# A change to a kernel

A Trainium2 kernel in Tile. Each change is traced through the code before it is run; then its result is given, and at the end why.

## The inputs

From the reference program:

~~~python
D_MODEL = 2048
BATCH = 1
SEQ = 512
DEPTH = 1
HEAD_DIM = 128
FOX_HEADS = 8
RET_HEADS = 8
FOX_WIDTH = FOX_HEADS * HEAD_DIM
RET_WIDTH = RET_HEADS * HEAD_DIM
N_BRANCH = 2
Q_BLOCK = 128
RET_CHUNK = 128
N_GROUPS = 4
EXPERTS_PER_GROUP = 8
N_EXPERTS = N_GROUPS * EXPERTS_PER_GROUP
TOP_K = 2
D_EXPERT = 512
EXPERT_BLOCK = 128
ROPE_BASE = 10000.0
EPS = 1e-6
IN_WIDTH = 3 * FOX_WIDTH + FOX_HEADS + 4 * RET_WIDTH + N_BRANCH * D_MODEL
kernel_name = 'fox_retnet_hier_moe_block'
_drawn_inputs = setup_inputs
def setup_inputs(seed: int = 0) -> dict:
    key = jax.random.key(seed)
    ks = jax.random.split(key, 20)
    f32 = jnp.float32
    nrm = lambda k, shape, scale: jax.random.normal(k, shape, f32) * scale
    x = jax.random.normal(ks[0], (BATCH, SEQ, D_MODEL), f32)
    offsets = jax.random.randint(ks[1], (BATCH, 1), 0, 1024, dtype=jnp.int32)
    positions = offsets + jnp.arange(SEQ, dtype=jnp.int32)[None, :]
    return {
        'x': x,
        'positions': positions,
        'norm_mix_w': 1.0 + nrm(ks[2], (DEPTH, D_MODEL), 0.02),
        'w_in': nrm(ks[3], (DEPTH, D_MODEL, IN_WIDTH), D_MODEL ** -0.5),
        'fox_b_f': 2.0 + nrm(ks[4], (DEPTH, FOX_HEADS), 0.1),
        'ret_gn_w': 1.0 + nrm(ks[5], (DEPTH, RET_WIDTH), 0.02),
        'w_branch': nrm(ks[6], (DEPTH, N_BRANCH, FOX_WIDTH, D_MODEL), FOX_WIDTH ** -0.5),
        'b_gate': nrm(ks[7], (DEPTH, N_BRANCH, D_MODEL), 0.01),
        'w_out': nrm(ks[8], (DEPTH, D_MODEL, D_MODEL), D_MODEL ** -0.5),
        'norm_ffn_w': 1.0 + nrm(ks[9], (DEPTH, D_MODEL), 0.02),
        'w_router_group': nrm(ks[10], (DEPTH, D_MODEL, N_GROUPS), D_MODEL ** -0.5),
        'b_router_group': nrm(ks[11], (DEPTH, N_GROUPS), 0.01),
        'w_router_expert': nrm(ks[12], (DEPTH, D_MODEL, N_EXPERTS), D_MODEL ** -0.5),
        'b_router_expert': nrm(ks[13], (DEPTH, N_EXPERTS), 0.01),
        'w1': nrm(ks[14], (DEPTH, N_EXPERTS, D_MODEL, D_EXPERT), D_MODEL ** -0.5),
        'w3': nrm(ks[15], (DEPTH, N_EXPERTS, D_MODEL, D_EXPERT), D_MODEL ** -0.5),
        'w2': nrm(ks[16], (DEPTH, N_EXPERTS, D_EXPERT, D_MODEL), D_EXPERT ** -0.5),
        'norm_final_w': 1.0 + nrm(ks[17], (D_MODEL,), 0.02),
    }
def setup_inputs(seed=0):
    import zlib
    import numpy as np
    out = dict(_drawn_inputs(seed))
    spreads = {}
    factors = {'ret_gn_w': 4.189,
     'b_gate': 8.0,
     'b_router_group': 22.255,
     'b_router_expert': 4.861,
     'norm_final_w': 7.997,
     'fox_b_f': 3.283,
     'norm_ffn_w': 3.441}
    for name, (base, spread) in spreads.items():
        noise = np.random.default_rng([zlib.crc32(name.encode()), seed]).standard_normal(out[name].shape)
        drawn = base * np.exp(spread * noise) if base else spread * noise
        out[name] = jnp.asarray(drawn.astype(out[name].dtype))
    for name, factor in factors.items():
        out[name] = (out[name] * factor).astype(out[name].dtype)
    return out
~~~

## The kernel

This version passes the check below. Parts that the changes do not touch are left out, as marked.

~~~python
# ... lines 1 to 3 stand in the diff
import concourse.tile as tile
from concourse import mybir
from concourse.bass import ds, IndirectOffsetOnAxis
from concourse.masks import make_identity
from concourse._compat import with_exitstack
F32 = mybir.dt.float32
F32R = mybir.dt.float32r
BF = mybir.dt.bfloat16
I32 = mybir.dt.int32
AF = mybir.ActivationFunctionType
OP = mybir.AluOpType
AX = mybir.AxisListType
PSUM = bass.MemoryType.PSUM
DRAM = bass.MemoryType.DRAM
P = 128
D = 2048
T = 512
NT = T // P
KT = D // P
H = 8
NG = 4
EPG = 8
NE = 32
DE = 512
SLOTS = 64
# ... lines 29 to 32 left out
def units_a():
# ... lines 34 to 42 left out
    for j in range(KT):
        u += [("g0", j, 0), ("g1", j, 0)]
    u += [("br", j, 0) for j in range(KT)]
# ... lines 46 to 48 left out
class Stream:
    def __init__(self, tc, raw, split):
        self.tc, self.nc, self.raw, self.split = tc, tc.nc, raw, split
        self.src, self.cur, self.half = None, None, 2
    def first(self, src):
        self.cur, self.half = self.raw.tile([P, 2, 2048], F32, name="wraw"), 0
        self.src = src
    def unit(self, src_of=None, after=None, whole=False):
        nc = self.nc
        if self.half == 2:
            self.cur, self.half = self.raw.tile([P, 2, 2048], F32, name="wraw"), 0
            nc.sync.dma_start(self.cur, src_of())
        w = self.cur[:, self.half, :]
# ... lines 62 to 69 stand in the diff
                nc.scalar.copy(hi, w)
                nc.vector.tensor_sub(lo, w, hi.bitcast(F32))
            self.half += 1
            return hi, lo
        if self.src is not None:
            n = 512 if self.half == 0 else 2048
        for q in range(2048 // n):
            c = slice(q * n, (q + 1) * n)
            if self.src is not None:
                nc.sync.dma_start(w[:, c], self.src[:, self.half, c])
                if n < 2048:
                    self.fill(q)
            nc.scalar.copy(hi[:, c], w[:, c])
            nc.vector.tensor_sub(lo[:, c], w[:, c], hi[:, c].bitcast(F32))
        self.half += 1
        if self.half == 2:
            self.src = None
        return hi, lo
def bcast_rows(src, off, n):
    return bass.AP(tensor=src.tensor, offset=src.offset + off, ap=[[0, P], [1, n]])
def rsqrt(nc, pool, v, n):
# ... lines 91 to 93 left out
    nc.vector.tensor_scalar(w.bitcast(I32), t.bitcast(I32), -1.0, float(0x5F3759DF),
                            op0=OP.mult, op1=OP.add)
    for _ in range(3):
        if n == 1:
            nc.vector.scalar_tensor_tensor(t, w, v, w, op0=OP.mult, op1=OP.mult)
# ... lines 99 to 101 left out
        nc.vector.tensor_scalar(t, t, -0.5, 1.5, op0=OP.mult, op1=OP.add)
# ... lines 103 to 105 left out
def hybrid_block(ctx, tc, a, out):
    nc = tc.nc
    order = units_a()
    pool = lambda name, bufs=1, **k: tc.tile_pool(name=name, bufs=bufs, **k)
    hold = lambda name, bufs=1, **k: ctx.enter_context(pool(name, bufs, **k))
    def b3(ap, *shape):
        return ap.to_broadcast([P] + list(shape))
    ctx.enter_context(tc.manual_schedule(engines={mybir.EngineType.SP}))
# ... lines 114 to 116 left out
    raw = hold("raw", 2)
    split = hold("split", 2)
    stream = Stream(tc, raw, split)
    pos = [0]
    def unit(kind, i, g=0, after=None):
        assert order[pos[0]] == (kind, i, g), (order[pos[0]], kind, i, g)
        k = pos[0]
        pos[0] += 1
        if k == 0:
            stream.first(a["wA"][0].rearrange("p (u n) -> p u n", u=2))
        return stream.unit(lambda: a["wA"][k // 2].rearrange("p (u n) -> p u n", u=2), after)
    nmw = consts.tile([P, KT], F32, name="nmw")
    nc.sync.dma_start(nmw, a["norm_mix_w"])
    ident = consts.tile([P, P], F32, name="ident")
    make_identity(nc, ident)
    nfw = consts.tile([P, KT], F32, name="nfw")
    nc.gpsimd.dma_start(nfw, a["norm_ffn_w"])
    NR = NG + NE
    gates_d = [[dram.tile([P, T], F32, name=f"gate{n}_{j}") for j in range(KT)] for n in range(2)]
    c_d = dram.tile([H, T], F32, name="c_d")
    ybuf = dram.tile([2 * T, D], F32, name="ybuf")
    scL = ExitStack()
    xin = scL.enter_context(pool("xload", 3, side="right"))
    scO = ExitStack()
    vp = scO.enter_context(pool("v", 8, reuse_waits="tile"))
    scX = ExitStack()
    xp = scX.enter_context(pool("xn", 1))
    xh = xp.tile([P, KT, T], F32R, name="xh")
    xl = xp.tile([P, KT, T], F32R, name="xl")
    scP = ExitStack()
    pj = scP.enter_context(pool("pj", 4, space=PSUM))
    psS = scP.enter_context(pool("psS", 2, space=PSUM))
    psT = scP.enter_context(pool("psT", 2, space=PSUM))
    scT = ExitStack()
    ca = scT.enter_context(pool("ca", 1, reuse_waits="tile"))
    at = scT.enter_context(pool("at", 2, reuse_waits="tile"))
    def work(name, shape=(P, T), dtype=F32):
        return at.tile(list(shape), dtype, name=name, tag="work", bufs=6)
# ... lines 155 to 157 left out
    def load_x(g, part=None):
# ... lines 159 to 161 left out
        parts = range(4) if part is None else (part,)
        nc.sync.dma_start(xt[:, parts[0]:parts[-1] + 1], a["xT"][:, 4 * g + parts[0]:4 * g + parts[-1] + 1])
        for kk in parts:
            k = 4 * g + kk
            nc.scalar.activation(xh[:, k], xt[:, kk], AF.Copy, scale=nmw[:, k:k + 1])
            nc.vector.scalar_tensor_tensor(xl[:, k], xt[:, kk], nmw[:, k:k + 1], xh[:, k].bitcast(F32),
                                           op0=OP.mult, op1=OP.subtract)
    stream.fill = lambda q: load_x(0, q)
    def inv_rms():
        ss = small.tile([P, NT], F32, name="ss4")
        for t in range(NT):
            xt = xin.tile([P, D], F32, name="xt")
            nc.sync.dma_start(xt, a["x"][t * P:(t + 1) * P])
            nc.scalar.activation(xt, xt, AF.Square, accum_out=ss[:, t:t + 1])
        nc.vector.tensor_scalar(ss, ss, 1.0 / D, EPS, op0=OP.mult, op1=OP.add)
        nc.vector.tensor_copy(rcol, rsqrt(nc, small, ss, NT))
        rr = psT.tile([P, NT, P], F32, name="pt")
        for t in range(NT):
            nc.tensor.matmul(rr[:, t], rcol[:, t:t + 1].to_broadcast([P, P]), ident, start=True, stop=True)
        nc.scalar.copy(rrow, rr.rearrange("p a b -> p (a b)"))
    def proj_T(kind, i):
        hi, lo = unit(kind, i)
        acc = pj.tile([P, T], F32, name="acc")
        for k in range(KT):
            wh, wl = hi[:, k * P:(k + 1) * P], lo[:, k * P:(k + 1) * P]
            nc.tensor.matmul(acc, wh, xh[:, k], start=(k == 0), stop=False)
            nc.tensor.matmul(acc, wh, xl[:, k], start=False, stop=False)
            nc.tensor.matmul(acc, wl, xh[:, k], start=False, stop=(k == KT - 1))
        return acc
    def proj_V(kind, q):
        v = [vp.tile([P, T], F32, name="v") for _ in range(NT)]
        accs = [pj.tile([P, T], F32, name="acc") for _ in range(NT)]
        for g in range(4):
            if kind == "fv" and q == 0 and g:
                load_x(g)
            hi, lo = unit(kind, q, g)
            for t in range(NT):
                for kk in range(4):
                    k = 4 * g + kk
                    s = slice(t * P, (t + 1) * P)
                    wh, wl = hi[:, kk * T:(kk + 1) * T], lo[:, kk * T:(kk + 1) * T]
                    nc.tensor.matmul(accs[t], xh[:, k, s], wh, start=(k == 0), stop=False)
                    nc.tensor.matmul(accs[t], xh[:, k, s], wl, start=False, stop=False)
                    nc.tensor.matmul(accs[t], xl[:, k, s], wh, start=False, stop=(k == KT - 1))
        if kind == "fv" and q == 0:
            inv_rms()
        for t in range(NT):
            nc.scalar.activation(v[t], accs[t], AF.Copy, scale=rcol[:, t:t + 1])
# ... lines 210 to 212 left out
    def decay():
        wf = xin.tile([P, KT, H], F32, name="wf", bufs=1)
        nc.gpsimd.dma_start(wf, a["w_f"])
        wfs = xin.tile([P, KT, 40], F32R, name="wfs", bufs=1)
        zz = work("zz", (P, KT, 24))
# ... lines 218 to 221 left out
        acc = pj.tile([P, T], F32, name="acc")
        for k in range(KT):
            nc.tensor.matmul(acc[:40], wfs[:, k], xh[:, k], start=(k == 0), stop=False)
            nc.tensor.matmul(acc[:40], wfs[:, k], xl[:, k], start=False, stop=(k == KT - 1))
# ... lines 226 to 231 left out
        nc.scalar.copy(e, acc[32:40])
        nc.vector.tensor_add(z, acc[0:H], e)
        nc.vector.tensor_mul(z, z, rrow[0:H])
        nc.vector.tensor_scalar_add(z, z, bf)
        nc.vector.scalar_tensor_tensor(e, z, -1.0, z, op0=OP.mult, op1=OP.max)
        nc.scalar.activation(e, e, AF.Exp, scale=-1.0)
# ... lines 238 to 240 left out
        nc.vector.tensor_tensor_scan(c, e, m, 0.0, op0=OP.mult, op1=OP.add)
        nc.gpsimd.dma_start(c_d, c)
        pt = psT.tile([P, 4, P], F32, name="pt")
        for t in range(NT):
            nc.tensor.transpose(pt[:, t, :H], c[:, t * P:(t + 1) * P], ident[:H, :H])
        nc.vector.tensor_copy(cq, pt[:, :, :H])
    zero = at.tile([P, P], F32, name="zero", bufs=1)
    nc.gpsimd.memset(zero, 0.0)
    def fox_head(h, v):
        acc = proj_T("fq", h)
        qT = at.tile([P, T], F32, name="qT")
        nc.vector.scalar_tensor_tensor(qT, acc, 1.0 / math.sqrt(P), rrow, op0=OP.mult, op1=OP.mult)
        acc = proj_T("fk", h)
        kT = at.tile([P, T], F32, name="kT")
        nc.vector.tensor_mul(kT, acc, rrow)
        ck = at.tile([P, T], F32, name="ck", bufs=1)
        nc.gpsimd.dma_start(ck, bcast_rows(c_d, h * T, T))
        po = psT.tile([P, 4, P], F32, name="pt")
        hs = slice((h % 4) * P, (h % 4 + 1) * P)
        for t in range(NT):
            n = (t + 1) * P
            ts_ = slice(t * P, n)
# ... lines 263 to 265 left out
            nc.vector.scalar_tensor_tensor(s[:, :n], S[:, :n], cq[:, t, h:h + 1], ck[:, :n],
                                           op0=OP.add, op1=OP.subtract)
# ... lines 268 to 275 left out
            rs = small.tile([P, 1], F32, name="rs")
            nc.vector.reciprocal(rs, sm)
            nc.vector.tensor_scalar_mul(s[:, :n], s[:, :n], rs)
            pp = psS.tile([P, T], F32, name="S")
            for j in range(t + 1):
                nc.tensor.transpose(pp[:, j * P:(j + 1) * P], s[:, j * P:(j + 1) * P], ident)
# ... lines 282 to 286 left out
        done = nc.scalar.copy(oT[h], po.rearrange("p a b -> p (a b)"))
        with tc.issue_after(done.ins):
            nc.scalar.dma_start(ybuf[h * P:(h + 1) * P].rearrange("p (a b) -> p a b", b=P),
                                zero[:, None, :].to_broadcast([P, D // P, P]))
    def rope_tables():
# ... lines 292 to 296 left out
        kk = work("kk")
# ... lines 298 to 301 left out
        nc.vector.tensor_scalar(kk, ang, 1.0 / (2 * math.pi), 12582912.0, op0=OP.mult, op1=OP.add)
        nc.vector.tensor_scalar(kk, kk, 12582912.0, None, op0=OP.subtract)
        c1, c2 = 6.28125, 2029.0 / 2 ** 20
        for c in (c1, c2, 2 * math.pi - c1 - c2):
            nc.vector.scalar_tensor_tensor(ang, kk, -c, ang, op0=OP.mult, op1=OP.add)
# ... lines 307 to 309 left out
        nc.vector.scalar_tensor_tensor(kk, ang, -1.0, ang, op0=OP.mult, op1=OP.max)
        nc.vector.tensor_scalar(kk, kk, -1.0, math.pi / 2, op0=OP.mult, op1=OP.add)
        nc.scalar.activation(cos, kk, AF.Sin)
# ... lines 313 to 315 left out
    def rotate(acc, cos, sin, name):
        sw = work("sw")
        nc.scalar.copy(sw[0:64], acc[64:128])
        nc.scalar.copy(sw[64:128], acc[0:64])
        r = at.tile([P, T], F32, name=name)
        nc.vector.tensor_mul(r, acc, cos)
# ... lines 322 to 324 left out
    def ret_head(h, v, cos, sin, gnw):
        qr = rotate(proj_T("rq", h), cos, sin, "qT")
        kr = rotate(proj_T("rk", h), cos, sin, "kT")
        acc = proj_T("rg", h)
        rg = work("rg")
        sg = work("sg")
        nc.vector.tensor_mul(rg, acc, rrow)
        nc.scalar.activation(sg, rg, AF.Sigmoid)
        nc.vector.tensor_mul(rg, rg, sg)
# ... lines 334 to 349 left out
        st = small.tile([P, NT, 6], F32, name="st")
        mv = small.tile([P, NT, 2], F32, name="mv")
        for t in range(NT):
            nc.vector.bn_stats(st[:, t], po[:, t])
            nc.vector.bn_aggr(mv[:, t], st[:, t])
        ve = small.tile([P, NT], F32, name="ve")
        nc.vector.tensor_scalar(ve, mv[:, :, 1], EPS, None, op0=OP.add)
        r = rsqrt(nc, small, ve, NT)
        on = work("on", (P, NT, P))
        for t in range(NT):
            nc.vector.tensor_scalar(on[:, t], po[:, t], mv[:, t, 0:1], r[:, t:t + 1],
                                    op0=OP.subtract, op1=OP.mult)
        pp = psS.tile([P, T], F32, name="S")
        for t in range(NT):
            nc.tensor.transpose(pp[:, t * P:(t + 1) * P], on[:, t], ident)
        nc.vector.scalar_tensor_tensor(oT[H + h], pp, gnw[:, h:h + 1], rg, op0=OP.mult, op1=OP.mult)
# ... lines 366 to 368 left out
    o_pool = scA.enter_context(pool("oT", 1, side="right", reuse_waits="tile"))
# ... lines 370 to 382 left out
    bg = ca.tile([P, 2, KT], F32, name="bg")
    nc.gpsimd.dma_start(bg, a["b_gate"])
    for j in range(KT):
        for n in range(2):
            acc = proj_T(f"g{n}", j)
            g = work("gs")
            nc.vector.tensor_mul(g, acc, rrow)
# ... lines 390 to 392 left out
    def split_o(pl, tag, i):
        oh.append(pl.tile([P, T], F32R, name=f"oh{i}", tag=tag))
        ol.append(pl.tile([P, T], F32R, name=f"ol{i}", tag=tag))
        hi = nc.scalar.copy(oh[i], oT[i])
        lo = nc.vector.tensor_sub(ol[i], oT[i], oh[i].bitcast(F32))
        return lo.ins, hi.ins
# ... lines 399 to 402 left out
    os_pool = scO.enter_context(pool("os", 2 * (2 * H - NT), reuse_waits="tile"))
    done = []
    for i in range(NT, 2 * H):
        done.append(split_o(os_pool, "os", i))
    scA.close()
    scM = ExitStack()
    mp = scM.enter_context(pool("mT", 1, side="right", reuse_waits="tile"))
    mh = [mp.tile([P, T], F32R, name=f"mh{j}") for j in range(KT)]
    ml = [mp.tile([P, T], F32R, name=f"ml{j}") for j in range(KT)]
    with pool("mtmp", 2, reuse_waits="tile") as mt:
        for j in range(KT):
            hi, lo = unit("br", j, after=done[3] if j == 1 else None)
            gs, bs = [], []
            for n in range(2):
                g = mt.tile([P, T], F32, name=f"g{n}")
                nc.gpsimd.dma_start(g, gates_d[n][j])
                gs.append(g)
                b = pj.tile([P, T], F32, name="acc")
                for k in range(H):
                    i = n * H + k
                    wh, wl = hi[:, i * P:(i + 1) * P], lo[:, i * P:(i + 1) * P]
# ... lines 424 to 426 left out
                bs.append(b)
            nc.vector.tensor_mul(gs[0], bs[0], gs[0])
            nc.vector.tensor_mul(gs[1], bs[1], gs[1])
            nc.vector.tensor_add(gs[0], gs[0], gs[1])
            nc.scalar.copy(mh[j], gs[0])
            nc.vector.tensor_sub(ml[j], gs[0], mh[j].bitcast(F32))
    scO.close()
    hp = hold("h3", 1, reuse_waits="tile")
    h3 = [hp.tile([P, NT, D], BF, name=f"h3_{i}") for i in range(3)]
    rp = [hold("route", 1, reuse_waits="tile")]
# ... lines 437 to 441 left out
    slot1 = rp[0].tile([P, 2, SLOTS], F32, name="slot1")
    nc.gpsimd.iota(slot1, pattern=[[0, 2], [1, SLOTS]], base=1, channel_multiplier=0,
# ... lines 444 to 461 left out
    nc.vector.tensor_add(sum100, ident[:, :NR], ident[:, 64:64 + NR])
    def f(name, *shape):
        return rp[0].tile([P] + list(shape), F32, name=name)
    with pool("wr", 1, reuse_waits="tile") as wrp, pool("ht", 2, reuse_waits="tile") as ht:
        wr = wrp.tile([P, KT, NR], F32, name="wr")
        nc.gpsimd.dma_start(wr, a["w_router"])
        nc.vector.tensor_mul(wr, wr, b3(nfw[:, :, None], KT, NR))
        wrs = wrp.tile([P, KT, 100], F32R, name="wrs")
        zr = ht.tile([P, KT, 28], F32, name="zr", tag="l1", bufs=1)
# ... lines 471 to 475 left out
        lgs = ht.tile([P, T], F32, name="l1", bufs=1)
        for c in range(4):
            cs = slice(c * T, (c + 1) * T)
            accs = [pj.tile([P, T], F32, name="acc") for _ in range(NT)]
            hc = ht.tile([P, NT, T], F32, name="hc", bufs=1)
            nc.gpsimd.dma_start(hc, a["x"].rearrange("(t p) d -> p t d", p=P)[:, :, cs])
            def residual(t):
                nc.vector.tensor_add(hc[:, t], accs[t], hc[:, t])
            def squares(t):
                sq = ht.tile([P, T], BF, name="sq", bufs=1)
                nc.scalar.activation(sq, hc[:, t], AF.Square, accum_out=ssh[:, t, c:c + 1])
            def turned(blocks):
                pt = psS.tile([P, T], F32, name="S")
                for n, (k, t) in enumerate(blocks):
                    nc.tensor.transpose(pt[:, n * P:(n + 1) * P], hc[:, t, k * P:(k + 1) * P], ident)
                hh = ht.tile([P, T], F32R, name="hh")
                hl = ht.tile([P, T], F32R, name="hl")
                nc.scalar.copy(hh, pt)
                nc.vector.tensor_sub(hl, pt, hh.bitcast(F32))
                return hh, hl
            def logits(d, p, hh, hl):
                nc.tensor.matmul(lg[p][:100], wrs[:, d], hh, start=(d == 0), stop=False)
                nc.tensor.matmul(lg[p][:100], wrs[:, d], hl, start=False, stop=(d == KT - 1))
            def halves(a, i):
                return (x[:, 2 * i * P:(2 * i + 2) * P] for x in a)
            def pair_logits(p, parts):
                for n, hhl in enumerate(parts):
                    for i in range(2):
                        logits(4 * c + 2 * n + i, p, *halves(hhl, i))
                i = nc.scalar.copy(lgs[:100, 2 * p * P:(2 * p + 2) * P], lg[p][:100])
# ... lines 506 to 511 left out
            def split_h(t):
                nc.scalar.copy(h3[0][:, t, cs], hc[:, t])
                nc.gpsimd.tensor_sub(hc[:, t], hc[:, t], h3[0][:, t, cs])
                nc.scalar.copy(h3[1][:, t, cs], hc[:, t])
                nc.gpsimd.tensor_sub(h3[2][:, t, cs], hc[:, t], h3[1][:, t, cs])
            last = c == 3
            for g in range(4):
                hi, lo = unit("wo", c, g)
                for t in range(NT):
                    if last and g == 3 and t == 3:
                        residual(0), residual(1)
                        p01 = pair(0)
                    for kk in range(4):
                        k = 4 * g + kk
                        s = slice(t * P, (t + 1) * P)
                        wh, wl = hi[:, kk * T:(kk + 1) * T], lo[:, kk * T:(kk + 1) * T]
                        nc.tensor.matmul(accs[t], mh[k][:, s], wh, start=(k == 0), stop=False)
                        nc.tensor.matmul(accs[t], mh[k][:, s], wl, start=False, stop=False)
                        nc.tensor.matmul(accs[t], ml[k][:, s], wh, start=False, stop=(k == KT - 1))
            if last:
# ... lines 532 to 535 left out
                logits_out = pair_logits(1, p23)
                for t in range(NT):
                    squares(t)
            else:
# ... lines 540 to 542 left out
                for k in range(4):
                    hhl = turned([(k, t) for t in range(NT)])
                    for p in range(2):
                        logits(4 * c + k, p, *halves(hhl, p))
# ... lines 547 to 550 left out
        nc.vector.tensor_scalar(vh, vh, 1.0 / D, EPS, op0=OP.mult, op1=OP.add)
        rh = rsqrt(nc, rp[0], vh, NT)
        nc.vector.tensor_mul(L, pv, b3(rh[:, :, None], NT, NR))
        nc.vector.tensor_add(L, L, b3(br[:, None, :], NT, NR))
    scM.close()
    scP.close()
    scC = ExitStack()
    rp[0] = scC.enter_context(pool("route2", 1, reuse_waits="tile"))
    idb = rp[0].tile([P, P], BF, name="idb")
    nc.gpsimd.tensor_copy(idb, ident)
    fold = rp[0].tile([P, P], F32, name="fold")
    half = P // 2
    nc.vector.tensor_add(fold[:, :half], ident[:, :half], ident[:, half:])
    nc.vector.tensor_add(fold[:, half:], ident[:, :half], ident[:, half:])
    iota32 = rp[0].tile([P, NE], F32, name="iota32")
    nc.gpsimd.iota(iota32, pattern=[[1, NE]], base=0, channel_multiplier=0,
                   allow_small_or_imprecise_dtypes=True)
    def first_max(src, *n):
# ... lines 569 to 571 left out
        tags.append(x)
        m, s, m2, oh = f(x + "m", *n[:-1]), scr.get(n) or f(x + "s", *n), f(x + "n", *n[:-1]), f(x + "o", *n)
        scr[n] = s
        rv = rev[:, :n[-1]]
        for _ in n[:-1]:
            rv = rv.unsqueeze(1)
        nc.vector.reduce_max(m, src, axis=AX.X)
        nc.vector.tensor_tensor(s, src, spread(m), op=OP.is_equal)
# ... lines 580 to 584 left out
    LE = L[:, :, NG:].rearrange("p t (g j) -> p t g j", g=NG)
    LE2 = f("LE2", NT, NG, EPG)
    _, oh1 = first_max(LE, NT, NG, EPG)
    gm, ohg = first_max(L[:, :, :NG], NT, NG)
    nc.vector.scalar_tensor_tensor(LE2, oh1, NEG, LE, op0=OP.mult, op1=OP.add)
    _, oh2 = first_max(LE2, NT, NG, EPG)
    A1 = f("A1", NT, NG, EPG)
    A = rp[0].tile([P, NT, NE], BF, name="A")
    A2 = aux[:, :, 8:40]
    ohg_b = b3(ohg[:, :, :, None], NT, NG, EPG)
# ... lines 595 to 597 left out
    psA = scC.enter_context(pool("psA", 2, space=PSUM))
    psG = scC.enter_context(pool("psG", 2, space=PSUM))
    psR = scC.enter_context(pool("psR", 2, space=PSUM))
    psY = scC.enter_context(pool("psY", 2, space=PSUM))
    rk = psY.tile([P, NT, NE], F32, name="rk", tag="y")
    for t in range(NT):
        for u in range(t):
            nc.tensor.matmul(rk[:, t], ones, A[:, u], start=(u == 0), stop=False)
        nc.tensor.matmul(rk[:, t], upper, A[:, t], start=(t == 0), stop=True)
    rank1 = f("rank1", NT, NE)
    nc.vector.scalar_tensor_tensor(rank1, rk, 1.0, A, op0=OP.add, op1=OP.mult)
    def split3(dst, src):
        r = f("s3", NT)
        nc.vector.tensor_copy(dst[:, :, 0], src)
        nc.vector.tensor_sub(r, src, dst[:, :, 0])
        nc.vector.tensor_copy(dst[:, :, 1], r)
        nc.vector.tensor_sub(dst[:, :, 2], r, dst[:, :, 1])
    split3(aux, rh)
    fwk = rp[0].tile([KT, P], F32, name="fwk")
# ... lines 617 to 624 stand in the diff
        for t in range(NT):
            i = eng.tensor_scalar(S[:, t], slot1.rearrange("p a b -> p (a b)"), rsel[:, t:t + 1], None,
                                  op0=OP.is_equal)
        gathering.append(i.ins)
        ax = psY.tile([P, 40], F32, name="ax", tag="y")
        for t in range(NT):
# ... lines 631 to 637 stand in the diff
            for d in range(8):
                for t in range(NT):
                    for i in range(3):
# ... lines 641 to 650 stand in the diff
                nc.tensor.matmul(ws, S[:, t], auxw[:, t], start=(t == 0), stop=(t == NT - 1))
            wsl = cp.tile([P, 1], F32, name="wsl", bufs=1)
            nc.vector.reduce_sum(wsl, ws, axis=AX.X)
            sp = psR.tile([P, NT, P], F32, name="tr")
            for t in range(NT):
                nc.tensor.matmul(sp[:, t], S[:, t], idb, start=True, stop=True)
            sT = cp.tile([P, NT, P], F32R, name="sT", bufs=1)
            nc.scalar.copy(sT, sp)
            return xs, rs, (wsl, sT)
        ix = cp.tile([P, 1], F32, name="ix", bufs=3)
        idx = cp.tile([P, 1], I32, name="idx", bufs=3)
# ... lines 662 to 753 stand in the diff
        cnt = psY.tile([P, NE], F32, name="cnt", tag="y")
        for t in range(NT):
            nc.tensor.matmul(cnt, ones, A[:, t], start=(t == 0), stop=(t == NT - 1))
        nb, gt, en = f("nb", NE), f("gt", NE), f("en", NE)
        nc.vector.tensor_scalar(nb, cnt, float(SLOTS), None, op0=OP.is_gt)
        for i in range(2, T // SLOTS):
            nc.vector.tensor_scalar(gt, cnt, float(i * SLOTS), None, op0=OP.is_gt)
            nc.vector.tensor_add(nb, nb, gt)
        nc.vector.memset(gt, 1.0)
        nc.vector.tensor_tensor_scan(en, gt, nb, 0.0, op0=OP.mult, op1=OP.add)
        sta, it = f("sta", NE), f("it", 1)
        nc.vector.tensor_sub(sta, en, nb)
        nc.vector.memset(it, 0.0)
        nblk = rp[0].tile([P, 1], I32, name="nblk")
        nc.vector.tensor_copy(nblk, en[:, NE - 1:NE])
# ... lines 769 to 775 stand in the diff
                j = 4 * g + k
                nc.tensor.matmul(b[:, k], ident[:KT, j:j + 1].to_broadcast([KT, P]), fwk, start=True, stop=True)
            nc.scalar.copy(fw[:, g * T:(g + 1) * T], b.rearrange("p a b -> p (a b)"))
        return fw
    def mixing():
        def softmax_parts(src, m, n, name):
            s, z = f(name + "x", NT, n), f(name + "z", NT)
            nc.vector.tensor_sub(s, src, b3(m[:, :, None], NT, n))
            nc.scalar.activation(s, s, AF.Exp)
            nc.vector.reduce_sum(z, s, axis=AX.X)
            nc.vector.reciprocal(z, z)
            return s, z
        _, pg = softmax_parts(L[:, :, :NG], gm, NG, "pg")
# ... lines 789 to 793 left out
        nc.vector.tensor_mul(pe, pe, b3(pz[:, :, None], NT, EPG))
        wt, wsum = f("wt", 2, NT), f("wsum", NT)
        for n, one in enumerate((A1, A2.rearrange("p t (g j) -> p t g j", g=NG))):
            nc.vector.tensor_mul(sel, one, b3(pe[:, :, None, :], NT, NG, EPG))
            nc.vector.reduce_sum(wt[:, n], sel, axis=AX.XY)
        nc.vector.tensor_add(wsum, wt[:, 0], wt[:, 1])
        nc.vector.reciprocal(wsum, wsum)
        nc.vector.tensor_mul(wsum, wsum, pg)
        for n in range(2):
            nc.vector.tensor_mul(wt[:, n], wt[:, n], wsum)
        wl, w2 = f("wl", NT), f("wl2", NT)
        nc.vector.tensor_mul(wl, wt[:, 0], A1.rearrange("p t g j -> p t (g j)")[:, :, NE - 1])
        nc.vector.tensor_mul(w2, wt[:, 1], A2[:, :, NE - 1])
# ... lines 807 to 819 stand in the diff
        if e == 12:
            with tc.issue_after(last_ins[-1].ins):
# ... lines 822 to 855 stand in the diff
                cs = slice(c * T, (c + 1) * T)
                pr = psY.tile([P, T], F32, name="y") if c % 2 else psA.tile([P, T], F32, name="ab")
                for i in range(3):
                    nc.tensor.matmul(pr, idb, h3[i][:, t, cs], start=(i == 0), stop=False)
                if c:
                    nc.tensor.matmul(pr, dg, y1[c], start=False, stop=False)
                nc.tensor.matmul(pr, sT[:, t], ys[:, cs], start=False, stop=True)
                nc.vector.scalar_tensor_tensor(r[:, cs], y0[c], wtf[:, 0, t:t + 1], pr,
                                               op0=OP.mult, op1=OP.add)
                if not c:
                    nc.vector.scalar_tensor_tensor(r[:, cs], y1[c], wtf[:, 1, t:t + 1], r[:, cs],
                                                   op0=OP.mult, op1=OP.add)
                nc.scalar.activation(pr, r[:, cs], AF.Square, accum_out=ss[:, c:c + 1])
                if c > 1:
                    nc.gpsimd.tensor_mul(r[:, cs], r[:, cs], fw[:, cs])
            v = small.tile([P, 1], F32, name="v1")
            nc.vector.reduce_sum(v, ss, axis=AX.X)
            nc.vector.tensor_scalar(v, v, 1.0 / D, EPS, op0=OP.mult, op1=OP.add)
            w = rsqrt(nc, small, v, 1)
            for c in (2, 0, 3, 1):
                cs = slice(c * T, (c + 1) * T)
                if c < 2:
                    nc.vector.scalar_tensor_tensor(r[:, cs], r[:, cs], w, fw[:, cs], op0=OP.mult, op1=OP.mult)
                else:
                    nc.scalar.activation(r[:, cs], r[:, cs], AF.Copy, scale=w)
            for c in (2, 0):
                cs = slice(c * T, (c + 2) * T)
# ... lines 883 to 889 stand in the diff
            nc.vector.tensor_scalar(ind, sta, it, None, op0=OP.is_le)
            nc.vector.tensor_scalar(tmp, en, it, None, op0=OP.is_gt)
            nc.vector.tensor_mul(ind, ind, tmp)
            nc.vector.tensor_mul(tmp, ind, iota32)
            nc.vector.reduce_sum(e1, tmp, axis=AX.X)
            nc.vector.tensor_copy(eid, e1)
            nc.vector.tensor_mul(tmp, ind, sta)
            nc.vector.reduce_sum(base, tmp, axis=AX.X)
            nc.vector.tensor_sub(base, it, base)
            nc.vector.tensor_scalar(base, base, 1.0, float(SLOTS), op0=OP.add, op1=OP.mult)
            rsel, tmp4 = f("rsel", NT), f("tmp4", NT, NE)
            nc.vector.tensor_mul(tmp4, rank1, b3(ind[:, None, :], NT, NE))
            nc.vector.reduce_sum(rsel, tmp4, axis=AX.X)
            nc.vector.tensor_scalar(rsel, rsel, base, None, op0=OP.subtract)
            nc.vector.tensor_scalar_add(it, it, 1.0)
            def is2(c):
                nc.vector.tensor_mul(tmp, c, ind)
                r = cp.tile([P, 1], F32, name="is2")
# ... lines 908 to 921 stand in the diff
    import numpy as np
    c = np.ascontiguousarray
    w = {k: np.asarray(v) for k, v in i.items()}
    win = w["w_in"][0].reshape(KT, P, -1)
    off = {"fq": 0, "fk": 1024, "fv": 2048, "rq": 3080, "rk": 4104, "rv": 5128, "rg": 6152,
           "g0": 7176, "g1": 7176 + 2048}
    wb = w["w_branch"][0].reshape(2 * H, P, D)
    wo = w["w_out"][0].reshape(KT, P, D)
    order = units_a()
    wa = np.empty((len(order) // 2, P, 2, 2048), np.float32)
    for n, (kind, j, g) in enumerate(order):
        if kind in ("fv", "rv"):
            s = win[4 * g:4 * g + 4, :, off[kind] + 512 * j:off[kind] + 512 * (j + 1)]
        elif kind == "br":
            s = wb[:, :, 128 * j:128 * (j + 1)]
        elif kind == "wo":
# ... lines 938 to 941 left out
    wm = np.empty((NE, 6, P, 2, 2048), np.float32)
    for n, k in enumerate(("w1", "w3")):
        s = w[k][0].reshape(NE, 2, 2, 4, P, DE)
        wm[:, 2 * n:2 * n + 2] = s.transpose(0, 1, 4, 2, 3, 5).reshape(NE, 2, P, 2, 2048)
    s = w["w2"][0].reshape(NE, 4, P, 2, 2, 512)
    wm[:, 4:6] = s.transpose(0, 3, 2, 4, 1, 5).reshape(NE, 2, P, 2, 2048)
# ... lines 948 to 953 left out
    return {
        "x": c(w["x"][0]), "positions": c(w["positions"]), "norm_mix_w": c(w["norm_mix_w"].reshape(KT, P).T),
        "xT": c(w["x"][0].T.reshape(KT, P, T).transpose(1, 0, 2)),
        "wA": wa.reshape(-1, P, 4096), "wM": wm.reshape(NE, 6, P, 4096),
        "w_f": c(win[:, :, 3072:3080].transpose(1, 0, 2)), "fox_b_f": c(w["fox_b_f"].reshape(H, 1)),
        "ret_gn_w": c(w["ret_gn_w"].reshape(H, P).T),
        "b_gate": c(w["b_gate"].reshape(2, KT, P).transpose(2, 0, 1)),
        "norm_ffn_w": c(w["norm_ffn_w"].reshape(KT, P).T),
        "w_router": c(np.concatenate([w["w_router_group"][0], w["w_router_expert"][0]], 1)
                      .reshape(KT, P, NG + NE).transpose(1, 0, 2)),
        "b_router": c(np.concatenate([w["b_router_group"], w["b_router_expert"]], 1)),
        "norm_final_w": c(w["norm_final_w"].reshape(1, D)),
        "rope": rope, "decay": c(dec.astype(np.float32)),
    }
def kernel(**inputs):
    import concourse.bacc as _bacc
    import concourse.tile as _tile
    from concourse import mybir as _mybir
    from concourse.bass_utils import run_bass_kernel_spmd as _run
    nc = _bacc.Bacc("TRN2", target_bir_lowering=False, num_devices=1)
    arrays, args = {}, {}
    for name, v in layout(inputs).items():
        arrays[f"in_{name}_dram"] = v
        args[name] = nc.dram_tensor(f"in_{name}_dram", v.shape, _mybir.dt.from_np(v.dtype),
                                    kind="ExternalInput").ap()
    out = nc.dram_tensor("out_0_dram", (T, D), F32, kind="ExternalOutput").ap()
    with _tile.TileContext(nc, schedule_with_timeline_sim=True) as tc:
        hybrid_block(tc, args, out)
    r = _run(nc, [arrays], core_ids=[0])
    return r.results[0]["out_0_dram"].reshape(1, T, D)
~~~

## The check

Each version is built for the chip and then run in the instruction-level simulator with its race detector on. The run must end, and the outputs must be finite and agree with the reference within bounds. A version can fail by a data race, a semaphore race, a deadlock, NaN or inf, wrong values, a read of memory that it has not written, or a refusal by the build. The simulator fills memory that was never written with NaN and refuses most reads of bytes that still belong to an earlier tile. Tile gives a tile its slot at its first write; tiles of one tag take their slots in the order in which the code first writes them, while other ready work may be reordered; a deadlock over slots is found when the kernel is built.

## Change 1, to the kernel above

~~~diff
--- before.py
+++ after.py
@@ -1,3 +1,4 @@
+import itertools
 import math
 from contextlib import ExitStack
 import concourse.bass as bass
@@ -62,8 +63,8 @@
         if whole:
             self.half += 1
             return w, None
-        hi = self.split.tile([P, 2048], F32R, name="whi")
-        lo = self.split.tile([P, 2048], F32R, name="wlo")
+        hl = self.split.tile([P, 2, 2048], F32R, name="whl")
+        hi, lo = hl[:, 0], hl[:, 1]
         n = 2048
         if after is not None:
             with self.tc.issue_after(after[0]), self.tc.issue_after(after[1]):
@@ -617,8 +618,7 @@
     nc.gpsimd.dma_start(fwk, a["norm_final_w"].rearrange("o (k p) -> (o k) p", p=P))
     auxw = rp[0].tile([P, NT, 3], BF, name="auxw")
     cp = scC.enter_context(pool("cx", 2, reuse_waits="tile"))
-    raw2 = scC.enter_context(pool("raw2", 1, reuse_waits="tile"))
-    split2 = scC.enter_context(pool("split2", 1, reuse_waits="tile"))
+    raw2 = scC.enter_context(pool("raw2", 2, reuse_waits="tile"))
     gathering = []
     def prep(rsel, is2, eng, late=False):
         S = cp.tile([P, NT, P], BF, name="S")
@@ -631,7 +631,7 @@
             nc.tensor.matmul(ax, S[:, t], aux[:, t], start=(t == 0), stop=(t == NT - 1))
         rs = cp.tile([P, 1], F32, name="rs", bufs=3)
         nc.vector.reduce_sum(rs, ax[:, 0:3], axis=AX.X)
-        xs = cp.tile([P, KT, 2, SLOTS], F32R, name="xs")
+        xs = cp.tile([P, KT, SLOTS], F32, name="xs")
         for g in range(2):
             ks = slice(8 * g, 8 * g + 8)
             gp = psG.tile([P, 8, SLOTS], F32, name="gp")
@@ -641,10 +641,7 @@
                         nc.tensor.matmul(gp[:, d], h3[i][:, t, (8 * g + d) * P:(8 * g + d + 1) * P],
                                          S[:, t, :SLOTS], start=(t == 0 and i == 0),
                                          stop=(t == NT - 1 and i == 2))
-            xg = cp.tile([P, 8, SLOTS], F32, name="xg", bufs=1)
-            nc.vector.tensor_mul(xg, gp, b3(nfw[:, ks, None], 8, SLOTS))
-            nc.scalar.copy(xs[:, ks, 0], xg)
-            nc.vector.tensor_sub(xs[:, ks, 1], xg, xs[:, ks, 0].bitcast(F32))
+            nc.vector.tensor_mul(xs[:, ks], gp, b3(nfw[:, ks, None], 8, SLOTS))
         if late:
             ws = psY.tile([P, 3], F32, name="ws", tag="y")
             for t in range(NT):
@@ -662,92 +659,71 @@
         nc.vector.reduce_sum(ix, ax[:, 3:6], axis=AX.X)
         nc.vector.scalar_tensor_tensor(idx, ix, 4096.0, is2(ax[:, 8:40]), op0=OP.add, op1=OP.add)
         return xs, rs, idx
-    def parts_mm(acc, st, hi, lo, k, first, last):
-        cs = slice(k * DE, (k + 1) * DE)
-        if lo is None:
-            nc.tensor.matmul(acc, st.bitcast(F32), hi[:, cs], start=first, stop=last)
-        else:
-            nc.tensor.matmul(acc, st, hi[:, cs], start=first, stop=False)
-            nc.tensor.matmul(acc, st, lo[:, cs], start=False, stop=last)
-    def gemm1(blk, unit):
+    def halves_mm(acc, st, w, first, last):
+        for m in range(2):
+            nc.tensor.matmul(acc[m * SLOTS:(m + 1) * SLOTS], st, w[m], start=first, stop=last)
+    def gemm1(blk, pieces):
         xs, rs, idx = blk
-        res = []
-        for n in range(2):
-            acc = psA.tile([P, DE], F32, name="ab")
-            for g in range(4):
-                hi, lo = unit()
-                for kk in range(4):
-                    k = 4 * g + kk
-                    st = xs[:, k].rearrange("p a b -> p (a b)")
-                    parts_mm(acc, st, hi, lo, kk, k == 0, k == KT - 1)
-            sb = cp.tile([P, DE], F32, name=f"ab{n}", bufs=1)
-            if n == 0:
-                nc.scalar.activation(sb, acc, AF.Copy, scale=rs)
-            else:
-                nc.vector.tensor_scalar_mul(sb, acc, rs)
-            tr = psR.tile([P, 4, P], F32, name="tr")
-            for k in range(4):
-                nc.tensor.matmul(tr[:, k], sb[:, k * P:(k + 1) * P], fold, start=True, stop=True)
-            res.append(tr)
+        acc = psA.tile([P, DE], F32, name="ab")
+        for g in range(4):
+            w = next(pieces)
+            for kk in range(4):
+                k = 4 * g + kk
+                halves_mm(acc, xs[:, k], [w[:, m, kk * DE:(kk + 1) * DE] for m in range(2)],
+                          k == 0, k == KT - 1)
+        sb = cp.tile([P, DE], F32, name="ab", bufs=1)
+        nc.scalar.activation(sb, acc, AF.Copy, scale=rs)
+        tr = psR.tile([P, 4, P], F32, name="tr")
+        for k in range(4):
+            nc.tensor.transpose(tr[:, k], sb[:, k * P:(k + 1) * P], ident)
         sg = cp.tile([P, 4, SLOTS], F32, name="sg", bufs=1)
-        nc.scalar.activation(sg, res[0][:, :, :SLOTS], AF.Silu)
-        gg = cp.tile([P, 4, SLOTS], F32, name="gg", bufs=1)
-        nc.vector.tensor_mul(gg, res[1][:, :, :SLOTS], sg)
-        gs = cp.tile([P, 4, 2, SLOTS], F32R, name="gs")
-        last_ins.append(nc.scalar.copy(gs[:, :, 0], gg))
-        last_ins.append(nc.vector.tensor_sub(gs[:, :, 1], gg, gs[:, :, 0].bitcast(F32)))
+        nc.scalar.activation(sg, tr[:, :, :SLOTS], AF.Silu)
+        gs = cp.tile([P, 4, SLOTS], F32, name="gs")
+        last_ins.append(nc.vector.tensor_mul(gs, tr[:, :, SLOTS:], sg))
         return gs, idx
     last_ins = []
     yp = []
-    def gemm2(blk, unit, late=False):
+    def gemm2(blk, pieces, late=False):
         gs, idx = blk
         if late:
             wsl, sT = idx
-            ys = yp[0].tile([P, D], F32R, name="ys")
+            ys = yp[0].tile([P, D], F32R, name="ys", tag="ysb")
         else:
             ysb = yp[0].tile([SLOTS, D], F32, name="ysb")
-        for c in range(4):
-            hi, lo = unit()
+        for q in range(2):
+            w = next(pieces)
             y = psY.tile([P, DE], F32, name="y")
             for k in range(4):
-                st = gs[:, k].rearrange("p a b -> p (a b)")
-                parts_mm(y, st, hi, lo, k, k == 0, k == 3)
-            yt = cp.tile([SLOTS, DE], F32, name="yt")
-            cs = slice(c * DE, (c + 1) * DE)
-            if late:
-                nc.scalar.activation(yt, y[SLOTS:], AF.Copy, scale=wsl[SLOTS:])
-                nc.vector.scalar_tensor_tensor(yt, y[:SLOTS], wsl[:SLOTS], yt, op0=OP.mult, op1=OP.add)
-                nc.scalar.copy(ys[:SLOTS, cs], yt)
-                nc.vector.tensor_sub(ys[SLOTS:, cs], yt, ys[:SLOTS, cs].bitcast(F32))
-            else:
-                nc.scalar.copy(yt, y[SLOTS:])
-                nc.vector.tensor_add(ysb[:, cs], y[:SLOTS], yt)
+                halves_mm(y, gs[:, k], [w[:, m, k * DE:(k + 1) * DE] for m in range(2)], k == 0, k == 3)
+            for m in range(2):
+                ym = y[m * SLOTS:(m + 1) * SLOTS]
+                cs = slice((2 * q + m) * DE, (2 * q + m + 1) * DE)
+                if late:
+                    yt = cp.tile([SLOTS, DE], F32, name="yt")
+                    nc.scalar.activation(yt, ym, AF.Copy, scale=wsl[m * SLOTS:(m + 1) * SLOTS])
+                    nc.scalar.copy(ys[:SLOTS, cs], yt)
+                    nc.vector.tensor_sub(ys[SLOTS:, cs], yt, ys[:SLOTS, cs].bitcast(F32))
+                elif m:
+                    nc.vector.tensor_copy(ysb[:, cs], ym)
+                else:
+                    nc.scalar.copy(ysb[:, cs], ym)
         if late:
             return sT, ys
         nc.gpsimd.indirect_dma_start(
             out=ybuf, out_offset=IndirectOffsetOnAxis(ap=idx[:SLOTS, :1], axis=0),
             in_=ysb, in_offset=None, bounds_check=2 * T - 1, oob_is_err=False)
-    class Turn:
-        def __init__(self, pools, then=None):
-            self.pools, self.then, self.n = pools, then or pools, {}
-        def tile(self, *args, name, **kw):
-            n = self.n[name] = self.n.get(name, -1) + 1
-            if n >= len(self.pools):
-                n, self.pools, self.n[name] = 0, self.then, 0
-            return self.pools[n].tile(*args, name=name, **kw)
-    early = pool("early", 1, reuse_waits="tile")
-    stream.raw = Turn([raw, raw, raw2, raw, early.__enter__()], [raw, raw2, raw])
-    stream.split = Turn([split, split, split2])
-    def unit_of(e, first, late=(), whole=()):
-        n = [0]
-        left = iter([p for p in range(first, 6 if first else 4) for _ in range(2)])
-        def nxt():
-            p = next(left)
-            n[0] += 1
-            return stream.unit(lambda: a["wM"][e, p].rearrange("p (u n) -> p u n", u=2),
-                               after=late[1] if late and n[0] - 1 in late[0] else None,
-                               whole=n[0] - 1 in whole)
-        return nxt
+    loads = iter(itertools.cycle([raw, raw, split, split, raw2, raw2]))
+    def piece_tile(pl):
+        return pl.tile([P, 2, 2048], F32, name="wraw", tag="whl" if pl is split else "wraw")
+    def w13(we, g):
+        return we.rearrange("(m q) p (u n) -> m q u p n", m=3, u=2)[:2, g // 2, g % 2].rearrange("m p n -> p m n")
+    def w2(we, q):
+        return we[4 + q].rearrange("p (u n) -> p u n", u=2)
+    def pieces_of(e, part):
+        for i in range(2 if part else 4):
+            w = piece_tile(next(loads))
+            nc.sync.dma_start(w, (w2 if part else w13)(a["wM"][e], i))
+            yield w
     def prep_e(e):
         return prep(rank1[:, :, e], lambda c: c[:, e:e + 1], nc.gpsimd if e else nc.vector, e == NE - 1)
     def extra_blocks():
@@ -769,7 +745,7 @@
         eid = rp[0].tile([P, 1], I32, name="eid")
         return nblk, eid, sta, en, it
     def spread_fw():
-        fw = cp.tile([P, D], F32, name="fw", tag="xs")
+        fw = yp[0].tile([P, D], F32, name="fw", tag="ysb")
         for g in range(4):
             b = psR.tile([P, 4, P], F32, name="tr")
             for k in range(4):
@@ -807,13 +783,14 @@
         nc.vector.tensor_add(wl, wl, w2)
         split3(auxw, wl)
         return wt
+    yp.append(scC.enter_context(pool("yout", 2, reuse_waits="tile")))
     x0 = prep_e(0)
     prev = None
     for e in range(NE):
         if e == NE - 1:
-            gemm2(prev, unit_of(e - 1, 4))
+            gemm2(prev, pieces_of(e - 1, 1))
             fw = spread_fw()
-        cur = gemm1(x0, unit_of(e, 0, () if e else ((1, 2), (gathering[0], logits_out.ins))))
+        cur = gemm1(x0, pieces_of(e, 0))
         if e == 8:
             with tc.issue_after(last_ins[-1].ins):
                 nblk, eid, sta, en, it = extra_blocks()
@@ -822,34 +799,26 @@
                 wtf = mixing()
         if e + 1 < NE:
             x0 = prep_e(e + 1)
-        if e == 1:
-            early.__exit__(None, None, None)
-            yp.append(scC.enter_context(pool("yout", 1, reuse_waits="tile")))
         if 0 < e < NE - 1:
-            gemm2(prev, unit_of(e - 1, 4))
+            gemm2(prev, pieces_of(e - 1, 1))
         prev = cur
     def diagonals():
-        dgs = cp.tile([P, NT, P], F32, name="dgs", tag="ab0", bufs=1)
+        dgs = cp.tile([P, NT, P], F32, name="dgs", tag="ab", bufs=1)
         for t in range(NT):
             nc.gpsimd.tensor_scalar_mul(dgs[:, t], ident, wtf[:, 1, t:t + 1])
         return dgs
     dgs = diagonals()
-    sT, ys = gemm2(prev, unit_of(NE - 1, 4, ((2, 3), [i.ins for i in last_ins[-1:-3:-1]]), (1,)), True)
+    sT, ys = gemm2(prev, pieces_of(NE - 1, 1), True)
     yv = ybuf.rearrange("(t p k) d -> t p k d", p=P, k=2)
     def combine(dgs, first=False):
         def load_y(t):
-            if first and t == NT - 1:
-                halves = [pl.tile([P, 2, D // 2], F32, name="ylast", tag="whi") for pl in (split, split2)]
-                for n in range(2):
-                    nc.sync.dma_start(halves[n], yv[t][:, :, n * D // 2:(n + 1) * D // 2])
-                return [[halves[c // 2][:, k, c % 2 * T:(c % 2 + 1) * T] for c in range(4)] for k in range(2)]
-            yb = stream.raw.tile([P, 2, D], F32, name="wraw")
+            yb = piece_tile(next(loads) if first else raw)
             nc.sync.dma_start(yb, yv[t])
             return [[yb[:, k, c * T:(c + 1) * T] for c in range(4)] for k in range(2)]
         ybs = [load_y(t) for t in range(NT)] if first else None
         for t in range(NT):
             y0, y1 = ybs[t] if first else load_y(t)
-            r = stream.split.tile([P, D], F32, name="wlo")
+            r = raw2.tile([P, D], F32, name="res", tag="wraw")
             dg = dgs[:, t]
             ss = small.tile([P, 4], F32, name="ss4")
             for c in (2, 3, 0, 1):
@@ -883,7 +852,6 @@
                 nc.sync.dma_start(out[t * P:(t + 1) * P, cs], r[:, cs])
     combine(dgs, True)
     n_extra = nc.values_load(nblk[0:1, 0:1], min_val=0, max_val=MAXBLK)
-    stream.raw, stream.split = raw2, split2
     with tc.If(n_extra > 0):
         with tc.For_i(0, n_extra, 1):
             ind, tmp, e1, base = f("ind", NE), f("tmp", NE), f("e1", 1), f("base", 1)
@@ -908,14 +876,13 @@
                 nc.vector.reduce_sum(r, tmp, axis=AX.X)
                 return r
             ev = nc.values_load(eid[0:1, 0:1], engines=[mybir.EngineType.SP], min_val=0, max_val=NE - 1)
-            def unit_dyn(first):
-                left = iter([p for p in range(first, 6 if first else 4) for _ in range(2)])
-                def nxt():
-                    p = next(left)
-                    src = a["wM"][ds(ev, 1), p].rearrange("e p (u n) -> (e p) u n", u=2)
-                    return stream.unit(lambda: src)
-                return nxt
-            gemm2(gemm1(prep(rsel, is2, nc.vector), unit_dyn(0)), unit_dyn(4))
+            def pieces_dyn(part):
+                we = a["wM"][ds(ev, 1)].rearrange("e q p n -> (e q) p n")
+                for i in range(2 if part else 4):
+                    w = piece_tile(raw2)
+                    nc.sync.dma_start(w, (w2 if part else w13)(we, i))
+                    yield w
+            gemm2(gemm1(prep(rsel, is2, nc.vector), pieces_dyn(0)), pieces_dyn(1))
         combine(diagonals())
     scC.close()
 def layout(i):
~~~

### Trace

1. The hunks in order.
- `itertools` is imported.
- `Stream.unit`: tags `whi` and `wlo` become one tag `whl`, [P, 2, 2048], with `hi`/`lo` as views.
- `raw2` goes from 1 to 2 bufs, and `split2` is gone.
- `xs` becomes [P, KT, 64] F32 with no hi/lo pair, and `xg` is gone.
- `gemm1`/`gemm2` put w1/w3 (or two output column groups) in partitions 0:64 and 64:128 of one PSUM bank.
- `ys` moves to tag `ysb`. `Turn` and `early` are replaced by `loads`, `piece_tile`, `w13`, `w2` and `pieces_of`.
- `fw` moves from `cp` tag `xs` to `yp[0]` tag `ysb`. `yout` opens once with 2 bufs before the expert loop.
- `dgs` uses tag `ab`. `combine` loads through `piece_tile`, and `r` sits in `raw2`.
- The extra-block loop uses `pieces_dyn`.

2. `Stream.unit`. `hl[:, 0]` is written by `nc.scalar.copy(hi[:, c], ...)` and `hl[:, 1]` by the `tensor_sub`. Both are written before their matmuls. The tag costs 2 × 16 KiB, equal to the two 8 KiB tags at 2 bufs each. Nothing is left open here.

3. Space. The removed items are `split2` (16 KiB), `early` (16 KiB), `xg`, `gg` and one `ab` tile; `xs` and `gs` also halve. The added items are 16 KiB in `raw2` and a second 8 KiB slot in `yout`. The total falls, so no sum is needed.

4. Do the weight views match the layout? `wm[:, 2n+h]` holds [P, u, 4·DE]. `w13` splits 6 into m=3, q=2, takes `[:2, g // 2, g % 2]`, and yields [P, m, 2048]. For g=0 it reads pieces 0 and 2 with u=0; for g=3, pieces 1 and 3 with u=1. That is k-tiles 4g..4g+3 of w1 and w3. `w2` reads piece 4+q with u=m. The layout's transpose (0, 3, 2, 4, 1, 5) gives (q, P, m, k, 512), so column group 2q+m is right, matching `cs`.

5. `halves_mm`: do the two groups in one bank disturb each other? For m=0 the output is `acc[0:64]`, for m=1 `acc[64:128]`. Both start at k=0 with `start=True`. The Trainium skill's PSUM page states that the start flag clears bits only in the written bank × the 32-partition quadrants written, and that groups in different quadrants are independent. Quadrants 0-1 and 2-3 are disjoint, so both sums survive. Stationary [128, 64] and moving [128, 512] are both F32 with K=128, so only column tiles are involved.

6. `gemm1` values. `rs` is per slot; `slot1` repeats 64 slots in two halves, so partitions 64:128 of `rs` repeat 0:64 and scale w3's rows correctly. Transposing `sb` gives `tr[:, k]` with columns 0:64 for w1 and 64:128 for w3. Silu reads the first and `tensor_mul(gs, tr[:, :, SLOTS:], sg)` the second. One PSUM input and one SBUF input are legal on VectorE. `fold` is now unused, which is harmless.

7. `gemm2` values. The not-late branch copies `y[0:64]` by ScalarE and `y[64:128]` by VectorE into `ysb[0:64]`. The late branch scales by the matching half of `wsl`, then writes `ys[:64]` and `ys[64:]`. The `tensor_sub` inputs `yt` and `ys[:SLOTS]` both start at partition 0, so the quadrant warning does not apply. The two readers of a bank are on different engines, which Tile orders.

8. Piece tiles. Experts take 32 × 4 + 32 × 2 = 192 pieces, and 192 mod 6 = 0. So `combine(dgs, True)` takes raw, raw, split, split for t=0..3, two tiles per pool with 2 slots each. `r` uses `raw2`, whose last pieces have been consumed. Each piece is consumed before the next pieces from its pool need its slot. No cycle appears there.

9. Tag `ab`. `dgs` takes the single slot after expert 31's transposes. The extra loop's `sb` waits for the first `combine` to finish with `dgs`, and `diagonals()` is called anew before the second `combine`. That order can be satisfied.

10. Tag `ysb`, 2 slots (A, B). Trips: `gemm2` for e=0 takes A, e=1 takes B, each released after its scatter. For e=29 and e=30 the tiles sit in B and A. Then `fw = yp[0].tile([P, D], F32, name="fw", tag="ysb")` takes B after 29's scatter, and `ys` takes A after 30's scatter. From here both slots are held.
Question: who asks for the tag next, and when are `fw` and `ys` read last?
The first `combine` reads `ys[:, cs]` in the `pr` matmul and `fw[:, cs]` in the final scaling. But `combine(diagonals())` stands inside `tc.If`, after the `For_i`, and its body reads the same closure variables `ys`, `sT` and `fw` again.

11. Between those two calls, inside `For_i`, stands `gemm2(gemm1(prep(rsel, is2, nc.vector), pieces_dyn(0)), pieces_dyn(1))`. It has `late=False`, so it runs `ysb = yp[0].tile([SLOTS, D], F32, name="ysb")`, a third tile of the tag. Its first write, `nc.scalar.copy(ysb[:, cs], ym)`, needs a slot. A is released only after the second `combine`'s matmuls on `ys`, and B only after its uses of `fw`. Both follow the loop, which cannot finish without `ysb`. That is a circular wait.

12. Does something break the cycle? Before the change `ys` had its own default tag beside `ysb`, and `fw` had one of two `xs` slots, leaving the other for the loop's `xs`. Now nothing in `yout` is left over: bufs is 2, with two live tiles. The block is traced at build even if `n_extra` is 0 at run time, because `tc.If` is a runtime branch. `reuse_waits="tile"` names no additional slot. `sT` is bufs=1 and only the late `prep` asks for it, so it is not part of this.

13. Remaining places. `gathering[0]` and `logits_out` lose their ordering use only. `pieces_dyn` with `ds(ev, 1)` flattens (1, 6) to 6 and feeds the same views. `ybuf` scatters and loads still meet through tracked DRAM accesses.

14. Weighing. The arithmetic, shapes and space hold. The slot cycle over tag `ysb` is certain on every schedule, because both occupants have readers that have to follow the third tile's first write. The forecast is a deadlock over slots, expected while the kernel is being built.

Verdict before the run: it deadlocks (chance of passing: 5 in 100).

### Result

The version deadlocked.

~~~text
DeadlockException: Deadlock detected!
Tile ysb_19293 (needed by I-18983, BassTileLoopBlock from kernel.py::856) is waiting for a slot of tag 'ysb' (without tag= or offset=, a tile's tag is its name) of pool 'yout' (bufs=2); all of that tag's slots are held by fw_18607, ys_18689.
If the tiles on a line above must be live at the same time, raise bufs= for their tag or give some of them another tag.
  line 947, in kernel: with _tile.TileContext(nc, schedule_with_timeline_sim=True) as tc:
~~~

## Trying a fix

Steps 10 to 12 found this fault: the message's `ysb_19293`, needed by the loop block, is the third tile of tag `ysb` in pool `yout` (bufs=2), and the holders `fw_18607` and `ys_18689` are the two tiles that the second `combine` still reads. A repair can supply a third slot.

~~~diff
--- before.py
+++ after.py
@@ -784,5 +784,5 @@
         split3(auxw, wl)
         return wt
-    yp.append(scC.enter_context(pool("yout", 2, reuse_waits="tile")))
+    yp.append(scC.enter_context(pool("yout", 3, reuse_waits="tile")))
     x0 = prep_e(0)
     prev = None
~~~

With three slots, `fw` and `ys` keep two through the second `combine`, and each pass of the loop takes and frees the third. The slot costs 8 KiB per partition. The change had freed about 15 KiB: 8 in `xs`, 2 each in `xg`, `ab` and `gs`, 1 in `gg`; `split2` pays for `raw2`, and `yout` equals `early`. So it should fit. The remaining risk is a fault in the column halves or dynamic loads that the deadlock hid. Chance of passing: 86 in 100.

The patched version passed the check.

The run confirms that a third slot ends the deadlock and that the larger pool fits; the patched version was not run on a chip. The run does not show how many passes the extra loop made at run time. The patch cures the fault for the check, adds no order, and gives up 8 KiB per partition of the space saved. A tag of its own with `bufs=1` for `fw` would also serve, at the same cost.

## Why change 1 failed

Tiles of one tag share its `bufs` slots, as the message says, and a slot is free again only after the last use of its tile. A tile written in a loop therefore cannot wait for one whose last read has to follow the loop. Before the change `ys` had its own tag beside `ysb`, and `fw` held one of the two `xs` slots, so the loop body found a slot for each tile that it wrote.

On a chip. The build stops while the instructions are being ordered, so no program exists and nothing reaches a chip.

The trace in hindsight. Steps 10 to 12 decided it.

Step 13 is right in "`gathering[0]` and `logits_out` lose their ordering use only": `gathering[0]` and `logits_out.ins` were the `after` argument that the removed `unit_of` passed to `stream.unit`, which ordered split copies that no longer exist, so nothing is left to order.

Recounted and right: 192 pieces and 192 mod 6 = 0. Step 3 is false in counting "a second 8 KiB slot in `yout`" as added: before the change `yout`, opened once `early` was closed, already held `ysb` and `ys` at 8 KiB each. Nor is `early` a saving there, because that 16 KiB `yout` followed it. Its conclusion that the total falls stands, and the third slot of the patch fits into what was freed. Step 7's "The two readers of a bank are on different engines" holds only where `late` is false: in the late branch `nc.scalar.activation(yt, ym, ...)` reads both halves on ScalarE, which does no harm. Step 10's letters A and B for slots are a guess about placement that the cycle does not need. The patched version keeps the lines of `halves_mm`, `w13`, `w2` and tag `ab`, and its pass speaks for them together, though no run tested one of them alone.

To carry over. When tiles are moved onto a shared tag, count those still to be read after a later loop, and check that a slot remains for any tile of that tag which the loop body itself writes.
